# A change to a kernel

A Trainium2 kernel in raw Bass. Each change is traced through the code before it is run; then its result is given, and at the end why.

## The inputs

From the reference program:

~~~python
D_MODEL = 2048
BATCH = 1
SEQ = 512
DEPTH = 1
DEC_BATCH = 8
DEC_SEQ = 1
PAST_LEN = 4096
PAGE_SIZE = 128
MIX_WIDTH = D_MODEL
POOL_WIDTH = D_MODEL // 4
POOL_WINDOWS = (2, 4, 8, 16)
POOL_GROUPS = len(POOL_WINDOWS)
POOL_GROUP_DIM = POOL_WIDTH // POOL_GROUPS
POOL_STATE = max(POOL_WINDOWS) - 1
CONV_WIDTH = D_MODEL // 4
CONV_K = 3
ATT_WIDTH = MIX_WIDTH - POOL_WIDTH - CONV_WIDTH
HEAD_DIM = 128
N_HEADS = ATT_WIDTH // HEAD_DIM
D_FF = ((8 * D_MODEL // 3 + 255) // 256) * 256
FFN_K = 3
QBLOCK = 128
EPS = 1e-6
D_IN = POOL_WIDTH + 3 * CONV_WIDTH + 3 * ATT_WIDTH + N_HEADS
kernel_name = "hybrid_pool_conv_fox_step"
_drawn_inputs = setup_inputs
def setup_inputs(seed: int = 0) -> dict:
    key = jax.random.key(seed)
    ks = jax.random.split(key, 32)
    f32 = jnp.float32
    n_pages = PAST_LEN // PAGE_SIZE
    n_used = DEC_BATCH * n_pages
    n_pool = n_used + max(1, n_used // 4)
    nrm = lambda k, shape: jax.random.normal(k, shape, f32)
    perm = jax.random.permutation(ks[0], n_pool)[:n_used]
    page_table = perm.reshape(DEC_BATCH, n_pages).astype(jnp.int32)
    return {
        "x_prompt": nrm(ks[1], (BATCH, SEQ, D_MODEL)),
        "x_sample": nrm(ks[2], (DEC_BATCH, DEC_SEQ, D_MODEL)),
        "cache_k": nrm(ks[3], (DEPTH, n_pool, PAGE_SIZE, N_HEADS, HEAD_DIM)),
        "cache_v": nrm(ks[4], (DEPTH, n_pool, PAGE_SIZE, N_HEADS, HEAD_DIM)),
        "cache_logf": jax.nn.log_sigmoid(2.5 + nrm(ks[5], (DEPTH, n_pool, PAGE_SIZE, N_HEADS))),
        "state_pool": nrm(ks[6], (DEPTH, DEC_BATCH, POOL_STATE, POOL_WIDTH)),
        "state_conv": nrm(ks[7], (DEPTH, DEC_BATCH, CONV_K - 1, CONV_WIDTH)),
        "state_ffn": nrm(ks[8], (DEPTH, DEC_BATCH, FFN_K - 1, D_FF)),
        "page_table": page_table,
        "norm1_g": 1.0 + 0.05 * nrm(ks[9], (DEPTH, D_MODEL)),
        "w_in": nrm(ks[10], (DEPTH, D_MODEL, D_IN)) * D_MODEL ** -0.5,
        "b_f": jax.random.uniform(ks[11], (DEPTH, N_HEADS), f32, 1.0, 4.0),
        "pool_w": nrm(ks[12], (DEPTH, POOL_GROUPS, POOL_GROUP_DIM, POOL_GROUP_DIM)) * POOL_GROUP_DIM ** -0.5,
        "pool_scale": 1.0 + 0.05 * nrm(ks[13], (DEPTH, POOL_WIDTH)),
        "conv_w": nrm(ks[14], (DEPTH, CONV_K, CONV_WIDTH)) * CONV_K ** -0.5,
        "q_norm_g": 1.0 + 0.05 * nrm(ks[15], (DEPTH, HEAD_DIM)),
        "k_norm_g": 1.0 + 0.05 * nrm(ks[16], (DEPTH, HEAD_DIM)),
        "out_norm_g": 1.0 + 0.05 * nrm(ks[17], (DEPTH, MIX_WIDTH)),
        "w_o": nrm(ks[18], (DEPTH, MIX_WIDTH, D_MODEL)) * MIX_WIDTH ** -0.5,
        "norm2_g": 1.0 + 0.05 * nrm(ks[19], (DEPTH, D_MODEL)),
        "w_up": nrm(ks[20], (DEPTH, D_MODEL, 2 * D_FF)) * D_MODEL ** -0.5,
        "ffn_conv_w": nrm(ks[21], (DEPTH, FFN_K, D_FF)) * FFN_K ** -0.5,
        "ffn_conv_b": 0.02 * nrm(ks[22], (DEPTH, D_FF)),
        "w_down": nrm(ks[23], (DEPTH, D_FF, D_MODEL)) * D_FF ** -0.5,
    }
def setup_inputs(seed=0):
    import zlib
    import numpy as np
    out = dict(_drawn_inputs(seed))
    spreads = {}
    factors = {'pool_scale': 2.98, 'ffn_conv_b': 7.335}
    for name, (base, spread) in spreads.items():
        noise = np.random.default_rng([zlib.crc32(name.encode()), seed]).standard_normal(out[name].shape)
        drawn = base * np.exp(spread * noise) if base else spread * noise
        out[name] = __import__('jax').numpy.asarray(drawn.astype(out[name].dtype))
    for name, factor in factors.items():
        out[name] = (out[name] * factor).astype(out[name].dtype)
    return out
~~~

## The kernel

This version passes the check below. Parts that the changes do not touch are left out, as marked.

~~~python
import concourse.bass as bass
import numpy as np
from concourse import mybir
from contextlib import ExitStack
F32 = mybir.dt.float32
F32R = mybir.dt.float32r
I32 = mybir.dt.int32
ALU = mybir.AluOpType
ACT = mybir.ActivationFunctionType
AX = mybir.AxisListType
P = 128
D_MODEL = 2048
SEQ = 512
DEC = 8
T = SEQ + DEC
HALF = T // 2
HEADS = 8
HD = 128
PAST = 4096
PAGES = PAST // P
POOL_G = 4
POOL_STATE = 15
CONV_T = 4
D_FF = 5632
KT = D_MODEL // P
FT = D_FF // P
FG = 4
GROUPS = FT // FG
EPS = 1e-6
SCALE = HD ** -0.5
MASKED = -1e30
T_U, T_B, T_C, T_X, T_Q, T_K, T_V, T_F = 0, 4, 8, 12, 16, 24, 32, 40
G1, G2, GO, PS, CW, QG, KG, FW, FB = 0, 16, 32, 48, 52, 64, 65, 66, 198
PARAM_ROWS = 66
RAW = 4096
CHUNK = 1024
RING = 4
CHUNKS = 80
MIX0 = CHUNKS + 1
HEAD0 = MIX0 + 12
# ... lines 41 to 60 stand in the diff
            done += take
            at += 1
        v_end.append(at - 1)
    return keys, values, k_end, v_end
KEYS, VALUES, K_END, V_END = page_slots()
OUT0 = TAIL + 3
OUT_CHUNKS = 32
# ... lines 68 to 73 stand in the diff
MISC_N = {s: n + 1 for n, s in enumerate(MISC)}
def tile_at(t):
    return T_Q + t if t < 8 else t - 8 + ((t - 8) // 16) * 8
class Count:
    def __init__(self, sem):
        self.sem, self.base, self.n = sem, 0, 0
    def inc(self, ins):
        ins.then_inc(self.sem, 1)
        self.n += 1
        return ins
    def value(self):
        return self.base + self.n
    def loop(self, i, start, per):
        self.base, self.n = i * per + start, 0
    def after(self, value):
        self.base, self.n = value, 0
def hybrid_layer_kernel(nc, a, o):
    ctx = ExitStack()
    with ctx:
        def sb(name, shape, dt=F32):
            return ctx.enter_context(nc.sbuf_tensor("t_" + name, shape, dt))
        def sem(name):
            return ctx.enter_context(nc.semaphore(name))
        with nc.sbuf_tensor("t_aux0", [P, KT * T], F32) as aux0:
            pass
        xh = sb("xh", [P, KT, T], F32R)
        with nc.sbuf_tensor("t_aux1", [P, KT * T], F32) as aux1:
            pass
        xl = sb("xl", [P, KT, T], F32R)
        r1 = sb("r1", [P, KT * T])
        xT = r1[:, :].rearrange("p (k t) -> p k t", k=KT)
        kring = r1[:, 0:RING * 1024].rearrange("p (s n) -> p s n", s=RING)
        vring = r1[:, KT * T - RING * 1024:KT * T].rearrange("p (s n) -> p s n", s=RING)
        with nc.sbuf_tensor("t_auxW", [P, 2 * RAW], F32) as auxW:
            pass
        wraw = sb("wraw", [P, 2, RAW])
        with nc.sbuf_tensor("t_auxH", [P, 4 * CHUNK], F32) as auxH:
            pass
        wh = sb("wh", [P, 4, CHUNK], F32R)
        with nc.sbuf_tensor("t_auxL", [P, 4 * CHUNK], F32) as auxL:
# ... lines 114 to 124 left out
        ptr = sb("ptr", [1, DEC * PAGES], I32)
        pti = sb("pti", [P, 2], I32)
        fraw = sb("fraw", [P, KT, HEADS])
        S = sb("S", [P, PAGES, HEADS])
        pr = sb("pr", [P, PAGES, HEADS])
# ... lines 130 to 152 left out
        with nc.sbuf_tensor("t_work", [P, 8192], F32) as work:
# ... lines 154 to 163 left out
        Eb = work[:, 2048:4096].rearrange("p (g h) -> p g h", h=HEADS)
# ... lines 165 to 175 left out
        ps = ctx.enter_context(nc.psum_tensor("ps", [P, 8, 512], F32))
# ... lines 177 to 203 left out
        k_loaded = [sem(f"k_page_loaded{j}") for j in range(RING)]
        v_loaded = [sem(f"v_page_loaded{j}") for j in range(RING)]
        k_used, v_used = sems("k_page_used v_page_used")
# ... lines 207 to 221 left out
        h_stored = [[sem(f"head_{n}_stored{j}") for j in range(2)] for n in ("values", "keys")]
# ... lines 223 to 247 left out
        v_pages = a["cache_v"].rearrange("l g t h d -> (l g) t (h d)")
# ... lines 249 to 255 left out
        PRIME = RING
# ... lines 257 to 291 left out
        at = [0, P, 3 * P, 6 * P, 10 * P]
        probs2 = [auxL[:, at[i]:at[i + 1]] for i in range(4)]
# ... lines 294 to 296 left out
        def head_slot(s):
            return divmod(s - HEAD0, HSTEP) if HEAD0 <= s < TAIL else None
# ... lines 299 to 304 left out
        def x2(t):
            if t < 8:
                return xT[:, t, 0:SEQ]
            at = 4096 + (t - 8) * SEQ if t < 14 else (t - 14) * SEQ
            return work[:, at:at + SEQ]
# ... lines 310 to 331 left out
        def _(pool):
# ... lines 333 to 343 left out
            cst.inc(pool.affine_select(out=cmask[:, :], in_=cmask[:, :], compare_op=ALU.is_ge, fill=MASKED,
                                       base=0, pattern=[[-1, P]], channel_multiplier=1))
            cst.inc(pool.affine_select(out=tri[:, :], in_=tri[:, :], compare_op=ALU.is_ge, fill=0.0,
                                       base=0, pattern=[[-1, P]], channel_multiplier=1))
            pool.wait_ge(const_ready, cst.value())
            tv = tri.rearrange("p (a c) -> p a c", c=PAGES)
            cst.inc(pool.affine_select(out=tv, in_=tv, compare_op=ALU.is_ge, fill=0.0, base=PAGES - 1,
                                       pattern=[[PAGES, P // PAGES], [0, PAGES]], channel_multiplier=-1))
            assert cst.value() <= N_CONST, cst.value()
            cst.inc(pool.memset(mx8[:, :], 0.0))
            pool.wait_ge(x_moved_act, 9)
            pool.wait_ge(x_moved_dve, 8)
            pool.dma_start(scrx.rearrange("k p t -> p k t"), xT).then_inc(x_spilled, 16)
            pool.wait_ge(small_loaded, 64)
            pool.wait_ge(n_lo, KT)
            cst.inc(pool.memset(sel[:, :], 1.0))
            pool.wait_ge(const_ready, cst.value())
            sv = sel.rearrange("p (a c) -> p a c", c=PAGES)
            cst.inc(pool.affine_select(out=sv, in_=sv, compare_op=ALU.is_equal, fill=0.0, base=0,
                                       pattern=[[-1, DEC], [0, PAGES]], channel_multiplier=1))
            assert cst.value() == N_CONST + 2, cst.value()
            for c in range(2):
                pool.indirect_dma_start(lf[:, c, :], None, lf_pages,
                                        bass.IndirectOffsetOnAxis(ap=pti[:, c:c + 1], axis=0)).then_inc(e_loaded, 16)
            pool.dma_start(o["pool_sample"][0, :, 0:POOL_STATE - 1, :],
                           a["state_pool"][0, :, 1:POOL_STATE, :]).then_inc(states_copied, 16)
            pool.dma_start(o["conv_sample"][0, :, 0:1, :], a["state_conv"][0, :, 1:2, :]).then_inc(states_copied, 16)
            pool.dma_start(o["ffn_sample"][0, :, 0:1, :], a["state_ffn"][0, :, 1:2, :]).then_inc(states_copied, 16)
            pool.wait_ge(f_cum, 1)
            pool.dma_start(scrc, fn[:, 0:SEQ]).then_inc(f_stored, 16)
            pool.wait_ge(f_kept, 2)
            pool.dma_start(o["logf_prompt"][0, 0].rearrange("(j p) h -> p j h", p=P), lfT[:, :, :]).then_inc(f_stored, 16)
            pool.dma_start(o["logf_sample"][0, :, 0, :], lfS[:, :]).then_inc(f_stored, 16)
            def sample_stores():
                for n, (dst, src) in enumerate(((o["k_sample"][0, :, 0].rearrange("b h d -> b (h d)"), krs),
                                                (o["v_sample"][0, :, 0].rearrange("b h d -> b (h d)"), vrs),
                                                (o["pool_prompt"][0, 0], rows1[0:POOL_STATE, 0:512]),
                                                (o["pool_sample"][0, :, POOL_STATE - 1, :], rows1[0:DEC, 512:1024]),
                                                (o["conv_prompt"][0, 0], rows2[0:2, 0:512]),
                                                (o["conv_sample"][0, :, 1, :], rows2[0:DEC, 512:1024]))):
# ... lines 384 to 394 stand in the diff
                    sample_stores()
            for i in range(RING):
                pool.wait_ge(v_used, DEC * PAGES + i + 1)
                pool.dma_start(vring[:, i, :], w_o_v[:, 10 + i // 2, 1024 * (i % 2):1024 * (i % 2 + 1)])\
                    .then_inc(v_loaded[i], 16)
            pool.wait_ge(z_act, 3)
            for b in range(DEC):
                pool.dma_start(o["ffn_sample"][0, b, 1, :].rearrange("(t n) -> t n", n=P),
                               astrows[:, b, :]).then_inc(states_copied, 16)
            for j in range(2):
                pool.dma_start(o["ffn_prompt"][0, 0, j, :].rearrange("(t n) -> t n", n=P),
                               astrows[:, DEC + j, :]).then_inc(states_copied, 16)
            pool.wait_ge(states_copied, 16 * 13)
            pool.wait_ge(f_stored, 48)
            pool.wait_ge(r_stored, 96)
        @block.sync
        def _(sp):
            sp.dma_start(xr[0:DEC, 3, :], a["x_sample"].rearrange("b t d -> (b t) d")).then_inc(xs_loaded, 16)
            xp = a["x_prompt"].rearrange("b (j p) d -> (b j) p d", p=P)
            for j in range(3):
                sp.dma_start(xr[:, j, :], xp[j]).then_inc(x_loaded[j], 16)
            pv = stg[:, :, :].rearrange("p a b -> p (a b)")
            def rows(lo, n, ap):
                at, row = (0, lo) if lo < P else (lo // P, lo % P)
                sp.dma_start(pv[row:row + n, at * P:(at + 1) * P], ap).then_inc(prow_loaded, 16)
            rows(G1, 16, a["norm1_g"][0].rearrange("(k p) -> k p", p=P))
            rows(G2, 16, a["norm2_g"][0].rearrange("(k p) -> k p", p=P))
            rows(GO, 16, a["out_norm_g"][0].rearrange("(k p) -> k p", p=P))
            rows(PS, 4, a["pool_scale"][0].rearrange("(k p) -> k p", p=P))
            for j in range(3):
                rows(CW + 4 * j, 4, a["conv_w"][0, j].rearrange("(k p) -> k p", p=P))
            rows(QG, 1, a["q_norm_g"])
            rows(KG, 1, a["k_norm_g"])
            for j in range(2):
                rows(P + j * FT, FT, a["ffn_conv_w"][0, j].rearrange("(k p) -> k p", p=P))
            rows(2 * P, FT, a["ffn_conv_w"][0, 2].rearrange("(k p) -> k p", p=P))
            rows(2 * P + FT, FT, a["ffn_conv_b"][0].rearrange("(k p) -> k p", p=P))
            sp.dma_start(bf[:, :], a["b_f"].rearrange("l h -> h l"),
                         allow_slow_non_contiguous=True).then_inc(small_loaded, 16)
            sp.dma_start(ptr[:, :], a["page_table"].rearrange("(o b) g -> o (b g)", o=1)).then_inc(small_loaded, 16)
# ... lines 435 to 440 left out
            def load_raw(n, slot, source, col, k=KT, width=2 * P):
# ... lines 442 to 445 left out
                sp.dma_start(wraw[:, slot, :].rearrange("p (k n) -> p k n", k=k),
                             source[:, :, bass.ds(col, width)]).then_inc(w_loaded[slot], 16)
            for n in range(2):
                load_raw(n, n, w_in_v, (T_Q + 4 + 2 * n) * P)
            for n in range(2):
                sp.wait_ge(q_step, Q_E0 + n)
                load_raw(n, n, w_in_v, (T_Q + 2 * n) * P)
            def number(n):
                return sp.value_load(ptr[0:1, bass.ds(n, 1)], min_val=0, max_val=N_POOL - 1)
            def page(ring, pages, loads, used, g, r, p):
                sp.wait_ge(used, r * PAGES + (p + 1))
                sp.dma_start(ring[:, p % RING, :],
                             pages[bass.ds(g, 1), :, :].rearrange("a p n -> (a p) n")).then_inc(loads[p % RING], 16)
            sp.wait_ge(small_loaded, 64)
            load_raw(2, 0, w_in_v, (T_Q + 4) * P)
            sp.wait_ge(q_step, Q_DONE)
            sp.dma_start(scrq, qrows).then_inc(q_stored, 16)
            sp.wait_ge(n_lo, KT)
            sp.wait_ge(x_spilled, 16)
            def load_q(r):
                if r >= 2:
                    sp.wait_ge(k_used, (r - 1) * PAGES + PRIME)
                sp.dma_start(qcur[r % 2], scrq[r:r + 1, :].broadcast_to([P, HEADS * HD])).then_inc(q_loaded[r % 2], 16)
            def weights(s):
                n, late = divmod(s + 7, 4)
                if late == 0 and 3 <= n < R_O:
                    t = 2 * n
                    load_raw(n, n % 2, w_in_v, tile_at(t) * P)
            sp.wait_ge(q_stored, 16)
            load_q(0)
            load_q(1)
            for s in range(KEY0, SLOTS):
                weights(s)
                for r in range(2, DEC):
                    if s == K_END[r - 1] - 4:
                        load_q(r)
                if s in (HEAD0 + 14, HEAD0 + 18):
                    m = (s - HEAD0 - 14) // 4
                    if m == 0:
                        sp.wait_ge(r_stored, 96)
                        sp.wait_ge(p_y, 2 * POOL_G)
                        sp.wait_ge(v_done, CONV_T)
# ... lines 488 to 493 stand in the diff
                                 res[:, 8:14, 0:SEQ]).then_inc(res_loaded, 16)
                    sp.dma_start(xS, res[:, :, SEQ:T]).then_inc(res_loaded, 16)
                if s == OUT0 + 1:
                    sp.wait_ge(x_lo, KT)
                    sp.dma_start(work[:, 0:2 * SEQ].rearrange("p (k t) -> p k t", k=2),
                                 res[:, 14:16, 0:SEQ]).then_inc(res_loaded, 16)
                kp = KEYS.get(s, [])
# ... lines 501 to 506 stand in the diff
                if s == OUT0 + 26:
                    load_raw(R_F, 0, w_up_v, 0)
            def out_rows(k):
                return w_o_v[:, k:k + 2, :]
            sp.wait_ge(w_lo, 4 * R_F)
            sp.wait_ge(ws_full, 8)
            sp.dma_start(wraw[:, 1, :].rearrange("p (k n) -> p k n", k=2), out_rows(8)).then_inc(w_loaded[1], 16)
            sp.wait_ge(v_used, DEC * PAGES + PRIME)
            sp.dma_start(strows, a["state_ffn"].rearrange("l b j (t n) -> t (l b j) n", n=P)).then_inc(g_states, 16)
            sp.wait_ge(w_lo, 4 * R_F + 4)
            sp.dma_start(wraw[:, 0, :].rearrange("p (k n) -> p k n", k=2), out_rows(12)).then_inc(w_loaded[0], 16)
            sp.wait_ge(y_norm, Y_O1)
            sp.dma_start(wraw[:, 1, :].rearrange("p (k n) -> p k n", k=2), out_rows(14)).then_inc(w_loaded[1], 16)
            sp.wait_ge(x2_ready, KT + 1)
            sp.dma_start(xT[:, 8:14, 0:SEQ], work[:, 4096:7168].rearrange("p (k t) -> p k t", k=6)).then_inc(x2_moved, 16)
            sp.dma_start(xT[:, 14:16, 0:SEQ], work[:, 0:2 * SEQ].rearrange("p (k t) -> p k t", k=2)).then_inc(x2_moved, 16)
            sp.wait_ge(y_norm, Y_O3)
            load_raw(R_F + 1, 1, w_up_v, D_FF)
            def down(i, n, slot, m):
                sp.wait_ge(w_lo, n * 4 - 4)
                rows_ = w_down_v[:, bass.ds(i * FG, FG), 1024 * m:1024 * (m + 1)]
                sp.dma_start(wraw[:, slot, :].rearrange("p (k n) -> p k n", k=FG), rows_).then_inc(w_loaded[slot], 16)
            def ffn_body(i, more):
                n = i * 6 + R_F
                load_raw(n + 2, 0, w_up_v, i * (FG * P) + 2 * P)
                load_raw(n + 3, 1, w_up_v, i * (FG * P) + (D_FF + 2 * P))
                if more:
                    load_raw(n + 4, 0, w_up_v, i * (FG * P) + FG * P)
                    down(i, n + 5, 1, 0)
                    down(i, n + 6, 0, 1)
                    load_raw(n + 7, 1, w_up_v, i * (FG * P) + (FG * P + D_FF))
                else:
                    down(i, n + 4, 0, 0)
                    down(i, n + 5, 1, 1)
            for i in range(GROUPS - 1):
                ffn_body(i, True)
            ffn_body(GROUPS - 1, False)
            yp = o["y_prompt"].rearrange("b (j p) d -> p (b j) d", p=P)
            for q in range(4):
# ... lines 546 to 555 left out
        def _(pe):
            def mm(out, lhsT, rhs, start=True, stop=True):
                return pe.matmul(out, lhsT, rhs, start=start, stop=stop)
# ... lines 559 to 561 left out
            pe.sem_inc(v_used, PRIME)
# ... lines 563 to 568 left out
            mm(ps[:, 6, P:2 * P], ones[:, :], sqx).then_inc(q_step, 1)
# ... lines 570 to 583 left out
            def norm(group):
                lo, hi, _, _ = norm_groups[group]
                pe.wait_ge(n_sum, norm_first[group] + hi - lo)
                for c in range(2 if group == 0 else 1):
                    w = HALF if group == 0 else SEQ
                    last = mm(ps[:, 4 + c, 0:w], ones[:, :], sumsq[group][:, c * w:(c + 1) * w])
                last.then_inc(n_full, 1)
            def sample_q(n):
# ... lines 592 to 594 left out
                for k in range(KT):
                    lane = 32 * (k % 4)
                    last = mm(ps[lane:lane + DEC, 7 - n // 2, 256 * (n % 2):256 * (n % 2 + 1)], xsn[:, k, :],
# ... lines 598 to 604 left out
            def f_part(k):
# ... lines 606 to 608 left out
                for c in range(2):
                    last = mm(ps[0:HEADS, 4 + c, 0:HALF], fraw[:, k, :], stg[:, k % 2, c * HALF:(c + 1) * HALF],
                              k == 0, k == KT - 1)
                last.then_inc(f_full, 1)
                if k == 6:
                    pe.wait_ge(q_step, Q_OUT)
                    for c in range(2):
                        last = mm(ps[0:DEC, 6 + c, :], lane8[:, :], osbq[:, c * 512:(c + 1) * 512])
                    last.then_inc(q_step, 1)
            def products(s, u, kt):
# ... lines 619 to 621 left out
                for w, x in ((block_h, xh), (block_h, xl), (block_l, xh)):
                    for b in range(2):
                        last = mm(ps[:, 2 * u + b, 0:HALF], w, x[:, kt, b * HALF:(b + 1) * HALF],
# ... lines 625 to 632 left out
                        before(kt)
                    pe.wait_ge(n_lo, normed + kt + 1)
                    if kt % 8 == 0:
                        pe.wait_ge(w_lo, g + 2 * us[-1] + half + 1)
                    for u in us:
                        last = products(2 * u + half, u, kt)
                        if u == 0 and kt == 7:
                            last.then_inc(w_used, 1)
                last.then_inc(w_used, 2 * len(us) - 1)
            def chunk(g, c, t, u, half):
                if half == 0:
                    pe.wait_ge(acc_free[u % 2], t)
                pe.wait_ge(w_lo, g + (c + 1))
                for k in range(8):
                    last = products(c % 4, u % 2, 8 * half + k)
                last.then_inc(w_used, 1)
            def tile(t):
                for half in range(2):
                    chunk(0, 2 * t + half, t // 2 + 1, t, half)
            def biases_full(ns):
                pe.wait_ge(e_bias, 1)
                for i in ns:
                    if i >= 2:
                        pe.wait_ge(e_kept, i - 1)
                    for n in range(4):
                        c, h = divmod(4 * i + n, HEADS)
                        last = tr(ps[:, 4 + i % 2, n * P:(n + 1) * P], lfE[:, c, h, :], P)
                    last.then_inc(e_full, 1)
            first_tiles(0, 1, 0, (0,), f_part)
            def logf_columns():
                pe.wait_ge(f_cum, 1)
                for j in range(4):
                    tr(ps[:, 4, j * HEADS:(j + 1) * HEADS], lgv[:, j * P:(j + 1) * P], HEADS)
                tr(ps[0:DEC, 4, 64:72], lgv[:, SEQ:T], HEADS).then_inc(f_cols, 1)
            def tails():
                pe.wait_ge(f_kept, 2)
                pe.wait_ge(e_scan, 1)
                pe.wait_ge(const_ready, N_CONST + 2)
                for c in range(2):
                    mm(ps[:, 5, c * HEADS:(c + 1) * HEADS], tri[:, :], Pc[:, c, 1024 - HEADS:1024], True, False)
# ... lines 673 to 682 stand in the diff
                for n in pages:
                    r, p = divmod(n, PAGES)
                    if p == 0:
                        pe.wait_ge(c_p, r + 1)
                        if r:
                            pe.wait_ge(o_rows, r)
                        else:
                            pe.wait_ge(o_zero, 1)
                    value_page(r, p)
            def misc(s):
                if s not in MISC_N:
                    return
                if MISC_N[s] > 1:
                    pe.wait_ge(m_read, MISC_N[s] - 1)
                if s - 1 in K_LAST:
                    pe.wait_ge(c_mx, K_LAST[s - 1] + 1)
                    last = tr(ps[0:HEADS, 7, 0:P], mx8[:, :], P)
                if s - 2 in K_LAST:
                    pe.wait_ge(c_dg, K_LAST[s - 2] + 1)
                    last = mm(ps[:, 7, P:P + HEADS], ones[0:HEADS, :], diag[:, :])
                if s - 4 in K_LAST:
                    pe.wait_ge(c_ps, K_LAST[s - 4] + 1)
                    last = mm(ps[:, 7, 136:144], ones[:, :], ps8[:, :])
                if s - 1 in V_LAST:
                    pe.wait_ge(o_rows, V_LAST[s - 1] + 1)
                    for h in range(HEADS):
                        last = mm(ps[:, 7, 144 + h:145 + h], osb[:, (h % 4) * P:(h % 4 + 1) * P], quad[:, h:h + 1])
                last.then_inc(m_written, 1)
            def states():
                for b in range(2):
                    pe.wait_ge(acc_free[b], CHUNKS // 4 + 1)
                pe.wait_ge(p_states, 48)
                for g in range(POOL_G):
                    tr(ps[:, 0, g * 120:(g + 1) * 120], strow[:, g * P:(g + 1) * P], 120)
                    last = tr(ps[:, 1, g * 16:(g + 1) * 16], cstrow[:, g * P:(g + 1) * P], 16)
                last.then_inc(p_tr, 1)
                pe.wait_ge(s_sq, 1)
                mm(ps[:, 6, 0:64], ones[:, :], sm[:, :, :].rearrange("p h b -> p (h b)")).then_inc(s_sum, 1)
            def sample_rows(n):
                src = ((lambda h: kSn[:, h, :]), (lambda h: projS[:, T_V + h, :]))[n]
                if n == 0:
                    pe.wait_ge(s_pd, 1)
                    mm(ps[:, 6, 64:128], ones[:, :], t3p).then_inc(s_sc, 1)
# ... lines 726 to 749 left out
            def pool_mix(g):
# ... lines 751 to 753 left out
                mm(ps[:, 2, :], poolw[:, g, :], pooled[:, 0:SEQ])
                mm(ps[:, 3, 0:DEC], poolw[:, g, :], pooled[:, SEQ:T]).then_inc(p_mm, 1)
# ... lines 756 to 765 left out
            def head(h, stage):
# ... lines 767 to 769 left out
                if stage == 1:
# ... lines 771 to 776 left out
                    mm(ps[:, 6, :], ones[:, :], sqs[b][:, 0, :])
                    mm(ps[:, 2, :], ones[:, :], sqs[b][:, 1, :]).then_inc(h_sum, 1)
                if stage == 2:
                    pe.wait_ge(h_cm, h + 1)
                    pe.wait_ge(h_ln, h + 1)
                    for i in range(4):
                        s = scores_ps(i)
                        mm(s, ones[0:HEADS, :], cmh[:, 0:(i + 1) * P], True, False)
                        last = mm(s[:, i * P:(i + 1) * P], ident[:, :], cmask[:, :], False, False)
                    last.then_inc(h_bias, 1)
                if stage == 3:
                    pe.wait_ge(h_qk, h + 1)
                    for i in range(4):
                        last = mm(scores_ps(i), qkv[b][:, 0, i * P:(i + 1) * P], qkv[b][:, 1, 0:(i + 1) * P], False, True)
# ... lines 791 to 799 left out
                if stage == 6:
                    pe.wait_ge(h_pC, 4 * h + 4)
                    pe.wait_ge(h_rowsC, 2 * h + 2)
                    for k in range(4):
                        last = mm(ps[:, 6, k * P:SEQ], vrow[b][:, k * P:(k + 1) * P], pT[:, k, k * P:SEQ], k == 0, k == 3)
                    last.then_inc(h_O, 1)
            def out_chunk(c, at, pages):
                t, half = divmod(c, 2)
                u = t % 2
                if half == 0:
                    pe.wait_ge(acc_free[u], CHUNKS // 4 + 1 + t // 2)
                if c == 2:
                    pe.wait_ge(x_rb, 3)
                pe.wait_ge(w_lo, CHUNKS + c + 1)
                for k in range(8):
# ... lines 815 to 819 left out
                    for w, x in ((block_h, xh), (block_h, xl), (block_l, xh)):
                        last = mm(ps[:, 2 * u, :], w, x[:, kt, 0:SEQ], kt == 0 and w is block_h and x is xh,
# ... lines 822 to 824 left out
                    if k == at:
                        value_pages(pages)
            def sample_out(n):
# ... lines 828 to 832 left out
                for k in range(8):
                    lane = 32 * (k % 4)
                    last = mm(ps[lane:lane + DEC, 5, 0:256], gS[:, k * DEC:(k + 1) * DEC],
                              wraw[:, n % 2, 256 * k:256 * (k + 1)], k < 4, k >= 4)
                last.then_inc(ws_full, 1)
            def sample_out_columns(n):
                pe.wait_ge(ws_kept, n + 1)
                for j in range(2):
                    at = (2 * n + j) * DEC
                    last = mm(ps[:, 6, at:at + DEC], wtmp[:, j * P:(j + 1) * P], lane8[:, :])
                last.then_inc(ws_tr, 1)
            def sample_out_attention(k0, rows):
                for k in (k0, k0 + 1):
                    for c in range(4):
                        last = mm(ps[32 * c:32 * c + DEC, 5, :], gS[:, k * DEC:(k + 1) * DEC], rows(k - k0, c),
                                  k == 8, k == KT - 1)
                return last
            def mix_totals(gs):
                for g in gs:
                    lo, hi, _ = mix_groups[g]
# ... lines 853 to 856 left out
                    mm(ps[:, g, :], ones[:, :], msum[g]).then_inc(x_tot, 1)
            for s in range(2, SLOTS):
                late = VALUES.get(s, [])
                if s < CHUNKS:
# ... lines 861 to 875 left out
                    biases_full((0, 1))
                if s == 10:
                    biases_full((2, 3))
                if s == 16:
                    pe.wait_ge(q_step, QO_SQ)
                    mm(ps[:, 6, 0:64], ones[:, :], sm[:, :, :].rearrange("p h b -> p (h b)")).then_inc(q_step, 1)
                if s == CHUNKS:
                    states()
                if s in (CHUNKS + 2, CHUNKS + 3):
                    sample_rows(s - CHUNKS - 2)
                if s in (MIX0 + 5, MIX0 + 11):
                    state_rows((s - MIX0 - 5) // 6)
                if pool_slot(s - 1) is not None:
                    pool_mix(pool_slot(s - 1))
                at_head = head_slot(s)
                if len(late) == 4:
                    value_pages(late[:2])
                    late = late[2:]
                if at_head and at_head[1] != 5:
                    head(*at_head)
                if s == TAIL:
                    mix_totals((0, 1))
                    pe.wait_ge(y_norm, Y_SQ)
                    pe.wait_ge(h_rowsC, 2 * HEADS)
                    mm(ps[:, 3, 0:64], ones[:, :], sqS[:, 0:64]).then_inc(y_norm, 1)
                if s == TAIL + 1:
                    mix_totals((2,))
                if s == LAST + 2:
                    pe.wait_ge(y_norm, YA_SQ)
                    mm(ps[:, 3, 64:128], ones[:, :], sqS[:, 64:128]).then_inc(y_norm, 1)
                value_pages(late)
                if at_head and at_head[1] == 5:
                    head(*at_head)
                misc(s)
            norm(1)
            def first_ffn_tiles(g):
                def between(u, kt):
                    if (u, kt) == (0, 1):
                        pe.wait_ge(y_norm, YA_N)
                        pe.wait_ge(ws_kept, 8)
# ... lines 916 to 922 stand in the diff
                        pe.wait_ge(w_loaded[0], 16 * (R_F // 2 + 3))
                        sample_out_attention(12, lambda k, c: wraw[:, 0, 2048 * k + 512 * c:2048 * k + 512 * (c + 1)])\
                            .then_inc(y_norm, 1)
                    if (u, kt) == (0, 10):
                        pe.wait_ge(w_loaded[1], 16 * (R_O // 2 + 7))
                        sample_out_attention(14, lambda k, c: wraw[:, 1, 2048 * k + 512 * c:2048 * k + 512 * (c + 1)])\
                            .then_inc(y_norm, 1)
                    if (u, kt) == (0, 13):
                        pe.wait_ge(y_norm, Y_OUT)
                        for t in range(KT):
                            last = mm(ps[:, 7, 256 + t * DEC:256 + (t + 1) * DEC], osb[:, (t % 4) * P:(t % 4 + 1) * P],
                                      ident[:, 32 * (t // 4):32 * (t // 4) + DEC])
                        last.then_inc(y_norm, 1)
                    if (u, kt) == (1, 0):
                        pe.wait_ge(y_norm, Y2_SQ)
                        mm(ps[:, 3, 0:P], ones[:, :], sqS).then_inc(y_norm, 1)
                        pe.wait_ge(g_states, 16)
                        for s in range(2 * DEC):
                            last = tr(ps[:, 6 + s // 11, (s % 11) * FT:(s % 11 + 1) * FT], strows[:, s, :], FT)
                        last.then_inc(g_tr, 1)
                for b in range(2):
                    if b:
                        pe.wait_ge(y_norm, Y2_LO)
                    for u in range(2):
                        if b == 0:
                            pe.wait_ge(acc_free[u], T_FF // 2 + 1)
                            pe.wait_ge(w_lo, g + 2 * u + 2)
                        for kt in range(KT):
                            if b == 0:
                                between(u, kt)
                                if u == 0:
                                    pe.wait_ge(n_lo, KT + kt + 1)
                            c, k = divmod(kt, 8)
                            block_h = wh[:, 2 * u + c, k * P:(k + 1) * P]
                            block_l = wl[:, 2 * u + c, k * P:(k + 1) * P]
                            for w, x in ((block_h, xh), (block_h, xl), (block_l, xh)):
                                last = mm(ps[:, 2 * u + b, 0:HALF], w, x[:, kt, b * HALF:(b + 1) * HALF],
                                          kt == 0 and w is block_h and x is xh, kt == KT - 1 and w is block_l)
                            if b and k == 7:
                                last.then_inc(w_used, 1)
# ... lines 963 to 966 left out
            def down(i, c0, t0, after=None):
                g = i * 24 + 4 * R_F
                for c in range(8):
# ... lines 970 to 972 left out
                    for m in range(2):
                        pe.wait_ge(acc_free[m], i * 12 + (t0 + c + 1))
                        for k in range(FG):
                            at = k * 256 + m * P
                            block_h = wh[:, c % 4, at:at + P]
                            block_l = wl[:, c % 4, at:at + P]
                            for w, x in ((block_h, hh), (block_h, hl), (block_l, hh)):
                                for b in range(2):
                                    last = mm(ps[:, 2 * m + b, 0:HALF], w, x[:, k, b * HALF:(b + 1) * HALF],
# ... lines 982 to 1010 left out
        def _(act):
# ... lines 1012 to 1024 left out
            def square(t, dst):
                act.activation(dst, xT[:, bass.ds(t, 1), :], ACT.Square).then_inc(n_sq, 1)
            def squares(group):
                lo, hi, _, _ = norm_groups[group]
# ... lines 1029 to 1045 left out
            def heads(group):
                lo, hi, _, _ = norm_groups[group]
# ... lines 1048 to 1071 left out
            def blocks(buf, c, down):
                return buf[:, c % 4, :].rearrange("p (k n) -> p k n", k=FG if down else 8)
# ... lines 1074 to 1120 left out
            def load_mixers():
                act.wait_ge(w_used, 4 + CHUNKS)
# ... lines 1123 to 1215 left out
            for s in range(SLOTS):
                if s + 4 < CHUNKS:
                    head(0, s + 4)
                if s == CHUNKS:
                    load_mixers()
                if s % 2 and s < CHUNKS:
# ... lines 1222 to 1226 left out
                for n in {9: (0, 1), 10: (2, 3)}.get(s, ()):
                    act.wait_ge(e_full, n + 1)
                    c, h = divmod(4 * n, HEADS)
                    copy(Eb[:, c * P:(c + 1) * P, h:h + 4].rearrange("p g h -> p h g"),
# ... lines 1231 to 1233 left out
                if s == CHUNKS:
# ... lines 1235 to 1238 left out
                if s in (CHUNKS + 2, CHUNKS + 3):
                    rows_out(s - CHUNKS - 2)
# ... lines 1241 to 1257 left out
                if s == TAIL:
# ... lines 1259 to 1261 left out
                if s == TAIL + 1:
                    mix_rstds((2,))
                if s == TAIL:
# ... lines 1265 to 1267 left out
                if TAIL <= s < TAIL + 2:
                    head(0, CHUNKS + 2 * (s - TAIL))
                    head(0, CHUNKS + 2 * (s - TAIL) + 1)
                if s == TAIL + 1:
# ... lines 1272 to 1275 left out
                if TAIL + 1 <= s < TAIL + 5:
                    for t in range(4 * (s - TAIL - 1), 4 * (s - TAIL)):
                        mix_head(t)
                if s >= OUT0:
                    c = s - OUT0
                    head(0, CHUNKS + c + 4)
# ... lines 1282 to 1298 left out
                if s in V_LAST:
                    r = V_LAST[s]
                    act.wait_ge(v_used, (r + 1) * PAGES + PRIME)
# ... lines 1302 to 1304 left out
                if s - 3 in K_LAST:
                    r = K_LAST[s - 3]
                    act.wait_ge(c_sub, r + 1)
                    probs = Eb[:, r * PAGES:(r + 1) * PAGES, :]
# ... lines 1309 to 1358 left out
        def _(dve):
# ... lines 1360 to 1364 left out
            dve.sem_inc(k_used, PRIME)
# ... lines 1366 to 1384 left out
            def sums(group):
                lo, hi, _, _ = norm_groups[group]
# ... lines 1387 to 1393 left out
            def norm(group, between=None):
                lo, hi, gcol, _ = norm_groups[group]
# ... lines 1396 to 1422 left out
            def blocks(buf, c, down):
                return buf[:, c % 4, :].rearrange("p (k n) -> p k n", k=FG if down else 8)
# ... lines 1425 to 1494 left out
            def key_page(r, p):
                dve.wait_ge(k_loaded[p % RING], r * (16 * PAGES // RING) + 16 * (p // RING + 1))
                dve.wait_ge(k_used, r * PAGES + (p + PRIME))
                if p == 0:
                    dve.wait_ge(q_loaded[r % 2], 16 * (r // 2 + 1))
                for h in range(HEADS):
                    last = dve.tensor_tensor_reduce(
                        out=junk[:, h * HD:(h + 1) * HD], in0=kring[:, p % RING, h * HD:(h + 1) * HD],
                        in1=qcur[r % 2][:, h * HD:(h + 1) * HD], scale=SCALE, scalar=0.0, op0=ALU.mult, op1=ALU.add,
                        accum_out=S[:, p, h:h + 1])
                last.then_inc(k_used, 1)
            def softmax(s):
                if s - 1 in K_LAST:
                    r = K_LAST[s - 1]
                    dve.wait_ge(k_used, r * PAGES + (PAGES + PRIME))
                    scored = Eb[:, r * PAGES:(r + 1) * PAGES, :]
# ... lines 1511 to 1532 left out
                if s - 3 in K_LAST:
                    r = K_LAST[s - 3]
                    scored = Eb[:, r * PAGES:(r + 1) * PAGES, :]
                    tt(scored, scored, maxall[:, r:r + 1, :].broadcast_to([P, PAGES, HEADS]),
                       ALU.subtract).then_inc(c_sub, 1)
                if s - 4 in K_LAST:
                    r = K_LAST[s - 4]
                    dve.wait_ge(c_p, r + 1)
                    dve.tensor_reduce(ps8[:, :], Eb[:, r * PAGES:(r + 1) * PAGES, :].rearrange("p g h -> p h g"), AX.X, ALU.add).then_inc(c_ps, 1)
# ... lines 1542 to 1557 left out
            def pool_part(g):
                if g == 0:
                    dve.wait_ge(w_used, 4 + CHUNKS)
# ... lines 1561 to 1668 left out
            def sample_sums(g0, g1, full):
                dve.wait_ge(y_norm, full)
                for g in range(g0, g1):
                    lo, hi, _ = mix_groups[g]
# ... lines 1673 to 1675 left out
            def sample_scale(g0, g1, ready):
                dve.wait_ge(y_norm, ready)
                for g in range(g0, g1):
                    lo, hi, _ = mix_groups[g]
                    last = tt(g3[:, lo:hi], g3[:, lo:hi], rsS[:, g:g + 1, :].broadcast_to([P, hi - lo, DEC]), ALU.mult)
                last.then_inc(y_norm, 1)
            def out_tile(t):
                u = t % 2
                dve.wait_ge(w_used, 4 + CHUNKS + 2 * t + 2)
                dve.wait_ge(res_loaded, 64)
                tt(x2(t), ps[:, 2 * u, :], x2(t), ALU.add).then_inc(acc_free[u], 1)
                dve.wait_ge(acc_free[u], CHUNKS // 4 + 2 + t // 2)
# ... lines 1688 to 1690 left out
            for s in range(SLOTS):
# ... lines 1692 to 1700 left out
                kp = [divmod(n, PAGES) for n in KEYS.get(s, [])]
# ... lines 1702 to 1704 left out
                if s in (CHUNKS, CHUNKS + 2, CHUNKS + 3):
                    sample_keys(max(0, s - CHUNKS - 1))
                if kp:
                    key_page(*kp[0])
                if s + 4 < CHUNKS:
# ... lines 1710 to 1719 left out
                if s == TAIL:
                    mix_sum(15, 2)
                    sample_squares(0, 8)
                if TAIL <= s < TAIL + 2:
                    if s == TAIL:
                        dve.wait_ge(h_O, HEADS)
                    weight_rest(0, CHUNKS + 2 * (s - TAIL))
                    weight_rest(0, CHUNKS + 2 * (s - TAIL) + 1)
                if s == TAIL + 1:
                    sample_sums(0, 2, Y_TOT)
                if s == TAIL + 2:
                    sample_scale(0, 2, Y_RS)
                if TAIL + 1 <= s < TAIL + 5:
                    for t in (4 * (s - TAIL - 1), 4 * (s - TAIL - 1) + 2):
# ... lines 1734 to 1737 left out
                if s == TAIL + 5:
                    step(dve, seq, dve.memset(sumsq[1], 0.0))
                if s >= OUT0:
                    c = s - OUT0
                    weight_rest(0, CHUNKS + c + 4)
# ... lines 1743 to 1777 left out
            def conv(i, tile, n, u):
                dve.wait_ge(acc_free[n], i * 12 + (T_FF // 2 + u // 2 + 2))
                A = abuf[:, n, :]
                at = tile % FG
                w = [fcur[:, j, at:at + 1] for j in range(3)]
                old = stcur.rearrange("p (b j) f -> p b j f", j=2)[:, :, :, at]
                dve.tensor_copy(ast[:, 0:DEC, bass.ds(i * 4 + tile, 1)], A[:, 514:522].unsqueeze(2))
                dve.tensor_copy(ast[:, DEC:DEC + 2, bass.ds(i * 4 + tile, 1)], A[:, 512:514].unsqueeze(2)).then_inc(g_kept, 1)
# ... lines 1786 to 1796 left out
            def group_constants(i):
                dve.tensor_copy(fcur, fw[:, :, bass.ds(i * FG, FG)])
                dve.tensor_copy(stcur, stfT[:, :, bass.ds(i * FG, FG)]).then_inc(g_cur, 1)
# ... lines 1800 to 1849 left out
def kernel(**inputs):
# ... lines 1851 to 1854 left out
    for name, value in inputs.items():
# ... lines 1856 to 1858 left out
    for name, shape in _OUTS:
# ... lines 1860 to 1862 left out
    return tuple(r.results[0][f"out_{name}"] for name, _ in _OUTS)
~~~

## The check

Each version is built for the chip and then run in the instruction-level simulator with its race detector on. The run must end, and the outputs must be finite and agree with the reference within bounds. A version can fail by a data race, a semaphore race, a deadlock, NaN or inf, wrong values, a read of memory that it has not written, or a refusal by the build. The simulator fills memory that was never written with NaN and refuses most reads of bytes that still belong to an earlier tile.

## Change 1, to the kernel above

~~~diff
--- before.py
+++ after.py
@@ -41,20 +41,21 @@
 HSTEP = 7
 TAIL = HEAD0 + HEADS * HSTEP
 KEY0 = 2
-K_RATE = 2
 def page_slots():
     keys, values, k_end, v_end = {}, {}, [], []
-    for n in range(DEC * PAGES):
-        keys.setdefault(KEY0 + n // K_RATE, []).append(n)
-    for r in range(DEC):
-        k_end.append(KEY0 + (PAGES * (r + 1) - 1) // K_RATE)
-    at = 0
+    at, n = KEY0, 0
+    while n < DEC * PAGES:
+        take = min(3 if at % 4 else 2, DEC * PAGES - n)
+        keys[at] = list(range(n, n + take))
+        k_end += [at] * ((n + take) // PAGES - n // PAGES)
+        n += take
+        at += 1
+    at = CHUNKS + 1
     for r in range(DEC):
         at = max(at, k_end[r] + 4)
         done = 0
         while done < PAGES:
-            rate = ((2 if at % 2 == 0 else 0) if at < CHUNKS else (2 if at % 3 else 0) if at < k_end[-1] else
-                    (4 if at % 2 == 0 else 2))
+            rate = (2 if at < HEAD0 else 4 if at % 3 and at < TAIL else 2)
             take = min(rate, PAGES - done)
             if take:
                 values[at] = [r * PAGES + done + i for i in range(take)]
@@ -68,6 +69,16 @@
 SLOTS = OUT0 + OUT_CHUNKS
 LAST = V_END[-1]
 assert LAST + 4 < SLOTS
+def value_places():
+    slot_of = {n: s for s, pages in VALUES.items() for n in pages}
+    places, held, loads = [], {}, [0] * RING + [DEC * PAGES // RING] * RING
+    for n in range(DEC * PAGES):
+        b = n % (2 * RING if K_END[-1] < slot_of[n] < TAIL else RING)
+        loads[b] += 1
+        places.append((b, loads[b], held.get(b, -1)))
+        held[b] = n
+    return places, max(held.get(b, -1) for b in range(RING, 2 * RING)), loads
+V_PLACES, V_WIDE, V_LOADS = value_places()
 K_LAST = {s: r for r, s in enumerate(K_END)}
 V_LAST = {s: r for r, s in enumerate(V_END)}
 MISC = sorted({s + d for s in K_END for d in (1, 2, 4)} | {s + 1 for s in V_END})
@@ -384,11 +395,13 @@
                     pool.wait_ge(r_copied, n + 1)
                     pool.dma_start(dst, src).then_inc(r_stored, 16)
             def value_loads(pages):
+                pages = [n for n in pages if V_PLACES[n][0] < RING]
                 numbers = [pool.value_load(ptr[0:1, n:n + 1], min_val=0, max_val=N_POOL - 1) for n in pages]
                 for n, g in zip(pages, numbers):
-                    pool.wait_ge(v_used, n + 1)
-                    pool.dma_start(vring[:, n % RING, :],
-                                   v_pages[bass.ds(g, 1), :, :].rearrange("a p n -> (a p) n")).then_inc(v_loaded[n % RING], 16)
+                    b, _, held = V_PLACES[n]
+                    pool.wait_ge(v_used, held + 1 + PRIME)
+                    pool.dma_start(vring[:, b, :],
+                                   v_pages[bass.ds(g, 1), :, :].rearrange("a p n -> (a p) n")).then_inc(v_loaded[b], 16)
             for s in range(SLOTS):
                 value_loads(VALUES.get(s, []))
                 if s == MIX0 + 12:
@@ -488,6 +501,7 @@
                     load_raw(R_O + m, m, w_o_v, 2 * m * P)
                 if s == TAIL:
                     sp.wait_ge(k_used, DEC * PAGES + PRIME)
+                    sp.wait_ge(v_used, V_WIDE + 1 + PRIME)
                     res = scrx.rearrange("k p t -> p k t")
                     sp.dma_start(xT[:, 0:8, 0:SEQ], res[:, 0:8, 0:SEQ]).then_inc(res_loaded, 16)
                     sp.dma_start(work[:, 4096:7168].rearrange("p (k t) -> p k t", k=6),
@@ -501,6 +515,16 @@
                 kg = [number(n) for n in kp]
                 for n, g in zip(kp, kg):
                     page(kring, k_pages, k_loaded, k_used, g, *divmod(n, PAGES))
+                vp = [n for n in VALUES.get(s, []) if V_PLACES[n][0] >= RING]
+                vg = [number(n) for n in vp]
+                for n, g in zip(vp, vg):
+                    b, _, held = V_PLACES[n]
+                    if held < 0:
+                        sp.wait_ge(k_used, DEC * PAGES + PRIME)
+                    else:
+                        sp.wait_ge(v_used, held + 1 + PRIME)
+                    sp.dma_start(kring[:, b - RING, :],
+                                 v_pages[bass.ds(g, 1), :, :].rearrange("a p n -> (a p) n")).then_inc(k_loaded[b - RING], 16)
                 n, late = divmod(s - OUT0 + 6, 4)
                 if late == 0 and 2 <= n < 8:
                     load_raw(R_O + n, n % 2, w_o_v, 2 * n * P)
@@ -673,10 +697,12 @@
                     last = mm(ps[:, 5, c * HEADS:(c + 1) * HEADS], sel[:, c * P:(c + 1) * P], lfS[:, :], False, True)
                 last.then_inc(e_tail, 1)
             def value_page(r, p):
-                pe.wait_ge(v_loaded[p % RING], r * (16 * PAGES // RING) + 16 * (p // RING + 1))
+                b, load, _ = V_PLACES[r * PAGES + p]
+                pe.wait_ge((v_loaded + k_loaded)[b], 16 * load)
+                buf = vring[:, b, :] if b < RING else kring[:, b - RING, :]
                 for c in range(2):
                     lane = 32 * (2 * (p % 2) + c)
-                    last = mm(ps[lane:lane + HEADS, 4, :], Eb[:, r * PAGES + p, :], vring[:, p % RING, c * 512:(c + 1) * 512],
+                    last = mm(ps[lane:lane + HEADS, 4, :], Eb[:, r * PAGES + p, :], buf[:, c * 512:(c + 1) * 512],
                               p < 2, p >= PAGES - 2)
                 last.then_inc(v_used, 1)
             def value_pages(pages):
@@ -916,7 +942,7 @@
                         pe.wait_ge(w_loaded[1], 16 * (R_O // 2 + 6))
                         sample_out_attention(8, lambda k, c: wraw[:, 1, 2048 * k + 512 * c:2048 * k + 512 * (c + 1)])
                         for i in range(RING):
-                            pe.wait_ge(v_loaded[i], 16 * (DEC * PAGES // RING + 1))
+                            pe.wait_ge(v_loaded[i], 16 * (V_LOADS[i] + 1))
                         sample_out_attention(10, lambda k, c: vring[:, 2 * k + c // 2, 512 * (c % 2):512 * (c % 2 + 1)])\
                             .then_inc(y_norm, 1)
                     if (u, kt) == (0, 5):
~~~

### Trace

1. The hunks in order.
- `page_slots`: keys go three per slot, or two when `at % 4 == 0`. Values start at slot 81 with new rates. This moves `K_END`, `V_END`, `MISC` and every access to `S`, `Eb` and PSUM banks 4 and 7 that hangs on them.
- `value_places`: a buffer 0..7, a load count and the previous holder for each value page.
- Pool `value_loads`: only buffers 0..3, `v_loaded[b]`, wait on `held`.
- SP at `TAIL`: an extra `v_used` wait before `xT[:, 0:8]` is overwritten.
- SP per slot: value pages into `kring`, signalled on `k_loaded`.
- PE `value_page`: buffer and semaphore come from `V_PLACES`.
- PE `between`: the final `v_loaded` count is `V_LOADS[i] + 1`.

2. Constants: `HEAD0` = 93, `TAIL` = 149, `OUT0` = 152, `SLOTS` = 184. Four key slots carry 11 pages. Slots 2..9 carry 22, slot 10 makes 25, slot 11 makes 28, slot 12 makes 30, and slot 13 takes pages 30, 31, 32. So `K_END[0]` = 13. Continuing gives `K_END` = 13, 25, 36, 48, 59, 71, 83, 94. Slot 94 takes 253..255, so 256 pages are placed.

3. Values. Row 0: slots 81..92 give 24 pages, 93 two, 94 four, 95 two, so it ends at 95. The rows after end at 105, 115, 125, 135, 145. Row 6 has 10 pages by slot 148, then two a slot to 159. Row 7 ends at 175. `LAST + 4` = 179 < 184 holds. Every row starts at least four slots after its `K_END`, after the ACT probabilities step of slot `K_END + 3`.

4. Places. Slots up to 94 hold pages 0..29, narrow. Slots 95..148 hold 30..201, buffers n % 8. Pages 202..255 are narrow. Is a buffer overwritten while read? Page 30 has b = 6, `held` = -1, so SP waits `k_used` ≥ 260, when all keys are consumed. Page 32 has b = 0, held 28, wait `v_used` ≥ 33, which is reached after page 28 is read, because PE starts at `PRIME` = 4. Page 38 has b = 6, held 30, wait 35. Page 202 has b = 2, held 194. All with an earlier holder close by `held + 1 + PRIME`.

5. Load counts. Each `kring` buffer was loaded 64 times for keys, and `loads` starts at 64 there, so page 30 waits `k_loaded[2]` ≥ 16 · 65. The preceding load was consumed before the next is issued, so no two DMAs in flight share a semaphore, the danger that the Trainium skill's DMA page describes. The last pages 252..255 sit in buffers 0..3. The later w_o loads wait `v_used` ≥ 257 + i, which is page 252 + i read, and `V_LOADS[i] + 1` counts that extra load.

6. `TAIL`. `V_WIDE`: 199 % 8 = 7, so it is 199, wait 204. `kring` is the first 4096 floats of `r1`; `xT[:, 0:8]` covers 4160 floats and `vring` starts at 4224. The new wait guards the overwrite. Closed.

7. Deadlock on SP? At slot 95 it waits for DVE to finish the keys, whose loads were issued by slot 94. At slot 107 it waits `r_stored` 96, filled by Pool after slot 93. Pool's slot 93 pages 24, 25 wait for pages 20, 21, read at slot 91. At slot 149 the wait needs page 199, loaded by SP at slot 148. No cycle appears in the printed lines.

8. `load_q(2)` comes at slot 21 and waits `k_used` ≥ 36, all of row 0, so `qcur[0]` is free.

9. `misc` collisions: slot 96 is `K_END[7] + 2` and `V_END[0] + 1`. The old schedule had the same kind: old `K_END[-1]` = 129, old row 3 values end at 130, both giving 131. The paired branch is therefore one that the reader lines already met. No bank 7 problem follows.

10. Now `S`, a single `[P, PAGES, HEADS]` buffer. `key_page` writes `accum_out=S[:, p, h:h + 1]` with p the page within the row. Softmax for row r runs at slot `K_END[r] + 1`. Before the change rows ended on slot boundaries: 30, 31 at slot 17, softmax at 18, page 32 at slot 18. Now slot 13 holds 30, 31, 32, so is `S[:, 0, :]` overwritten by row 1 before row 0's scores are taken? By the printed slot order, yes. Slot 25 holds 63, 64, 65, so `S[:, 0]` and `S[:, 1]` are both replaced. Rows ending at slots 48, 71 and 83 share a slot too; slots 36 and 59 end exactly.

11. What orders softmax after that foreign write? `dve.wait_ge(k_used, r * PAGES + (PAGES + PRIME))` gives 36 for row 0, which page 31 meets. Page 32 raises the count to 37 and is not covered. For row 1 the wait is 68, while pages 64 and 65 raise it to 69 and 70. The Trainium skill's Vector engine page says that the DRAIN does not make a same-engine read-after-write safe and that a semaphore (or an intervening op) is needed. `key_page` itself waits on its own engine's previous increment before reusing `junk`, so this kernel orders DVE against itself explicitly. The read of `S` by softmax is in left-out lines, as are the second and third key pages of a slot; any intervening DVE wait that covers page 32 would also be there.

12. Would the values show it? Page 0 of a row lies about 31 · 128 positions before the end. With `log_sigmoid(2.5 + n)` averaging near -0.12, its bias is about -470 and its weight underflows to zero. Page 1 is alike. Replaced scores there would hardly move an output, so wrong values are not the likely first sign; the unordered write and read is.

13. Slots now have three keys. `key_page(*kp[0])` is printed and the rest is left out. If it handled only `kp[1]`, the third page would never be consumed and the run would hang; this is not shown.

14. Weighing: the value ring through `kring` closes. The certain defect is that the next row's page writes `S` before softmax takes the old row, with a wait one or two increments short of covering that write. The forecast is a data race on `S`. If a left-out wait happens to order them, the run would probably pass, because the damaged scores have no weight.

Verdict before the run: it fails with a data race (chance of passing: 36 in 100).

### Result

The version failed with a data race.

~~~text
RaceCondition: Single-core race (core 0)
READ(t_S) without proper synchronization with prior op WRITE(t_S) which is DVE instruction #639, but this READ is only synchronized with DVE instructions through #638.
Prior Instruction I-30877 : DVE TENSOR_TENSOR_REDUCE wait:S[q_of_sequence_loaded1]>=16 out=[dt.float32@t_work_set+4096:[[8192, 128], [1, 128]], dt.float32@t_S_set:[[256, 128], [1, 1]]] in=[dt.float32@t_r1_set:[[8320, 128], [1, 128]], dt.float32@t_work_set+5120:[[8192, 128], [1, 128]], 0, 0.08838834764831845] isa_opcode=174 verify=True op_name=TENSOR_TENSOR_REDUCE rd1_en=True subdim=0 shape=CustomDveShape.TTSS imm2=0.0 row=1 perf_max=0 stateful=False 
Current Instruction I-30886 : DVE TensorTensor wait:S[k_page_used]>=36 out=[dt.float32@t_work_set+2048:[[8192, 128], [1, 256]]] in=[dt.float32@t_S_set:[[256, 128], [1, 256]], dt.float32@t_work_set+2048:[[8192, 128], [1, 256]]] op=AluOpType.add  update:S[scores_biased]++1
~~~

## Trying a fix

Steps 10 and 11 found it. The message's write is row 1's first `accum_out` into `S[:, 0, 0:1]`, DVE #639; the biasing read waits `k_page_used` >= 36, covering through #638. `take` must stop at `PAGES`; a larger wait would order the read but keep overwritten scores.

~~~diff
--- before.py
+++ after.py
@@ -46,5 +46,5 @@
     at, n = KEY0, 0
     while n < DEC * PAGES:
-        take = min(3 if at % 4 else 2, DEC * PAGES - n)
+        take = min(3 if at % 4 else 2, PAGES - n % PAGES)
         keys[at] = list(range(n, n + take))
         k_end += [at] * ((n + take) // PAGES - n // PAGES)
~~~

Each row now takes twelve slots, so `K_END` is 13, 25, 37, 49, 61, 73, 85, 97, and softmax precedes the next row's first write as in the passing kernel. `VALUES` stays as it was; wide placement starts at slot 98 with page 38, whose first load waits for all keys. Buffer counts follow `value_places`. The earlier softmax slots may still meet a left-out use of bank 7 or `Eb`; that is the main risk. Chance of passing: 75 in 100.

The patched version passed the check.

The run confirms that ending every row with its slot removes the race, and that three key pages in a slot and value pages in `kring` pass; the patched version was not run on a chip. The patch cures the fault. The softmax's place within its slot rested on left-out lines. The patch gives up part of the packing: keys end at slot 97, not 94, and pages 30, 31, 36 and 37 return to `vring`.

## Why change 1 failed

The deciding rule comes from the message and the code: a read on the same engine, here DVE, needs a wait or an explicit drain that covers the last write, and a single per-row buffer must be read before the next row refills it. Two pages per slot divide 32, which protected these lines before the change. The overwrite is real on a chip too, but page 0's weight likely underflows, so visible harm is unclear (not run).

The trace in hindsight. Steps 10 and 11 decide the case, and they hold. Step 11 rested on left-out softmax lines, now settled by the printed read of `t_S`. Step 13's doubt about a third key page is settled in the simulator by the patched version, which also takes three in most slots. The value pages in `kring` (steps 4 to 7) pass there as well, though with wide placement from page 38 on. The coincidence of step 9 was not tested by that pass: with `K_END[7]` at 97, slot 96 serves `V_END[0] + 1` alone. Step 12's underflow estimate was not run.

To carry over. When a change alters how many pages a slot takes, check that a single per-row buffer such as `S` is still read before the next row's first write to it. Ending each row with its slot is one way to keep that order when the read comes in the next slot.
